# A change to a kernel

A Trainium2 kernel in Tile. Each change is traced through the code before it is run; then its result is given, and at the end why.

## The inputs

From the reference program:

~~~python
D_MODEL = 1024
BATCH = 1
SEQ = 256
DEPTH = 1
N_MIXERS = 2
EPS = 1e-6
ATT_Q_HEADS = 16
ATT_KV_HEADS = 4
ATT_GROUP = ATT_Q_HEADS // ATT_KV_HEADS
ATT_HEAD_DIM = 64
WINDOW = 128
ATT_BLOCK = 128
REL_BUCKETS = 32
REL_MAX_DIST = 128
RET_HEADS = 4
RET_QK_DIM = D_MODEL // RET_HEADS
RET_V_DIM = 2 * RET_QK_DIM
RET_CHUNK = 128
ROPE_BASE = 10000.0
FFN_HIDDEN = -(-8 * D_MODEL // (3 * 256)) * 256
DEPTH_2 = 2
GRID_W = 64
CTX_LEN = 256
LN_EPS = 1e-5
HEAD_DIM = 64
N_HEADS_A = D_MODEL // (2 * HEAD_DIM)
V_DIM = 2 * HEAD_DIM
QK_W = N_HEADS_A * 2 * HEAD_DIM
V_W = N_HEADS_A * V_DIM
ATTN_OUT = V_W
ATTN_SCALE = HEAD_DIM ** -0.5
Q_BLOCK = 128
ROPE_AXIS_PAIRS = HEAD_DIM // 4
CHUNK = 128
SGU_GROUPS = 4
SGU_W = D_MODEL // 2
SGU_GC = SGU_W // SGU_GROUPS
AB_IN = 2 * QK_W + V_W + 2 * SGU_W
AB_OUT = ATTN_OUT + SGU_W
AB_SPLITS = [QK_W, 2 * QK_W, 2 * QK_W + V_W, 2 * QK_W + V_W + SGU_W]
POOL_WINDOWS = (2, 4, 8, 16)
N_POOL_GROUPS = len(POOL_WINDOWS)
P_HEADS = 8
def setup_inputs(seed=0):
    out = dict(first_inputs(seed))
    for name, value in second_inputs(seed + 1).items():
        if name != "x":
            out[name + "_2"] = value
    return out
def setup_inputs(seed=0):
    import zlib
    import numpy as np
    out = dict(_drawn_inputs(seed))
    spreads = {}
    factors = {'att_sink': 64.0,
     'mix_norm_pre': 3.535,
     'mix_norm_post': 2.702,
     'ffn_norm_post': 3.246,
     'ada_b_2': 2.995,
     'diff_lam_2': 5.476,
     'diff_norm_g_2': 23.652,
     'sgu_ln_g_2': 22.225,
     'sgu_ln_b_2': 45.488,
     'sgu_b_2': 7.431,
     'pool_scale_2': 4.878}
    for name, (base, spread) in spreads.items():
        noise = np.random.default_rng([zlib.crc32(name.encode()), seed]).standard_normal(out[name].shape)
        drawn = base * np.exp(spread * noise) if base else spread * noise
        out[name] = __import__('jax').numpy.asarray(drawn.astype(out[name].dtype))
    for name, factor in factors.items():
        out[name] = (out[name] * factor).astype(out[name].dtype)
    return out
~~~

## The kernel

This version passes the check below. Parts that the changes do not touch are left out, as marked.

~~~python
# ... lines 1 to 3 stand in the diff
import concourse.bass as bass
import concourse.tile as tile
from concourse import mybir
from concourse._compat import with_exitstack
F32 = mybir.dt.float32
F32R = mybir.dt.float32r
F16 = mybir.dt.float16
I32 = mybir.dt.int32
U32 = mybir.dt.uint32
AF = mybir.ActivationFunctionType
OP = mybir.AluOpType
AX = mybir.AxisListType.X
P = 128
D = 1024
KD = 8
NTOK = 256
FFT = 22
EPS = 1e-6
LN_EPS = 1e-5
ALPHA = 4.0 ** 0.25
LAM_INIT = 0.8 - 0.6 * math.exp(-0.3 * 0)
NEG = -3.0e38
GSC = 16384.0
PAIRS = [(a, 16 // (a + 1)) for a in range(16)]
NCAND = sum(n for _, n in PAIRS)
C_MPRE, C_MPOST, C_FPRE, C_FPOST = 0, 8, 16, 24
C_AB1, C_CC, C_AB2 = 32, 80, 88
C_LNG, C_LNB = 184, 216
C_DNG, C_SGUB, C_PSC = 248, 249, 253
NCOLS = 261
K_ID, K_REV, K_COS, K_SIN, K_CAND = 0, 128, 256, 384, 512
NK = 512 + 64
LOOK = 2
class _Weights:
    def __init__(self, plan, load, split):
        self.plan, self.load, self.split = plan, load, split
        self.raw, self.parts = {}, {}
        self.loaded = self.done = self.used = 0
    def load_to(self, n):
        while self.loaded < min(n, len(self.plan)):
            self.raw[self.loaded] = self.load(self.plan[self.loaded][1])
            self.loaded += 1
    def split_to(self, n):
        while self.done < min(n, len(self.plan)):
            self.load_to(self.done + 1)
            r = self.raw.pop(self.done)
            self.parts[self.done] = self.split(r, self.plan[self.done][2])
            self.done += 1
            self.load_to(self.done + LOOK)
    def ahead(self, n):
        self.split_to(self.used + n)
    def use(self, key, look=LOOK):
        assert self.plan[self.used][0] == key, (self.plan[self.used][0], key)
        self.split_to(self.used + 1 + look)
        w = self.parts.pop(self.used)
        self.used += 1
        return w
def _plan(t):
    p = [(("q", j), t["att_q"][j], None) for j in range(8)]
    p += [(("o", k), t["att_o"][k], "big" if k >= 8 - O_TAIL else None) for k in range(8)]
    for j in range(FFT):
# ... lines 65 to 71 stand in the diff
            p += [(("pi", k), t["pool_in"][k], "pool" if k == 0 else None) for k in range(8)]
            p += [(("pg", k), t["pool_grp"][k], "big") for k in range(2)]
            p += [(("po", k), t["pool_out"][k], BIG[k % 2] if k >= 8 - TAIL else None) for k in range(8)]
        p += [(("wn", li, k), t["wn"][li, k], "pool" if k == 0 else None) for k in range(8)]
        p += [(("wq", li, g), t["wq"][li, g - 8], "pool" if g in Q_POOL else None) for g in range(8, 16)]
        def u(a, b):
            return [(("u", li, e), t["u"][li, e], None) for e in range(a, b)]
        def v(a, b):
            return [(("v", li, e), t["v"][li, e], BIG[e % 2] if e >= P - TAIL else None) for e in range(a, b)]
        p += u(0, 112) + v(0, 16) + u(112, 128) + v(16, 128)
    return p
TAIL = 4
# ... lines 84 to 94 stand in the diff
@with_exitstack
def tile_two_blocks(ctx: ExitStack, tc: tile.TileContext, t: dict, taps=None):
    nc = tc.nc
    ctx.enter_context(nc.allow_non_contiguous_dma(reason="bias table and small rows"))
    taps = taps or {}
    const = ctx.enter_context(tc.tile_pool(name="const", bufs=1))
    p_t4 = ctx.enter_context(tc.tile_pool(name="t4", bufs=4))
    p_raw = ctx.enter_context(tc.tile_pool(name="raw", bufs=5))
    p_hi = ctx.enter_context(tc.tile_pool(name="hi", bufs=3))
    p_lo = ctx.enter_context(tc.tile_pool(name="lo", bufs=3))
    p_h = ctx.enter_context(tc.tile_pool(name="hT", bufs=1))
    p_big = ctx.enter_context(tc.tile_pool(name="big", bufs=7))
    p_s1 = ctx.enter_context(tc.tile_pool(name="s1", bufs=5))
    p_sm = ctx.enter_context(tc.tile_pool(name="sm", bufs=16))
    p_c8 = ctx.enter_context(tc.tile_pool(name="c8", bufs=6))
    p_pk = ctx.enter_context(tc.tile_pool(name="pk", bufs=1))
    ps_mm = ctx.enter_context(tc.tile_pool(name="mm", bufs=8, space=bass.MemoryType.PSUM))
    p_dr = ctx.enter_context(tc.tile_pool(name="dr", bufs=1, space=bass.MemoryType.DRAM))
    ctx.enter_context(tc.manual_schedule())
    adma = nc.scalar.dma_start
    vec, act, pool, pe, dma = nc.vector, nc.scalar, nc.gpsimd, nc.tensor, nc.sync.dma_start
    def tap(name, src, view=None):
        if name in taps:
            dma(out=taps[name] if view is None else view(taps[name]), in_=src)
    def tap_acc(name, acc):
        if name in taps:
            for i in range(4):
                y = s1(512)
                vec.tensor_copy(out=y, in_=acc[i])
                tap(name, y, lambda a, i=i: a[i // 2 * P:i // 2 * P + P, i % 2 * 512:i % 2 * 512 + 512])
    def mm(shape):
        n = int(np.prod(shape[1:]))
        v = ps_mm.tile([P, 512], F32, tag="mm", name="mm")[:, 0:n]
        return v.rearrange("p (a b) -> p a b", b=shape[2]) if len(shape) == 3 else v
    def t4(n=1024, dt=F32):
        b = p_t4.tile([P, 1024], F32, tag="t4", name="t4")
        return (b if dt == F32 else b.bitcast(dt))[:, 0:n]
    def s1(n=256, dt=F32):
        return p_s1.tile([P, 512], dt, tag="s1", name="s1")[:, 0:n]
    def sm(n):
        return p_sm.tile([P, 16], F32, tag="sm", name="sm")[:, 0:n]
    def c8():
        return p_c8.tile([P, 8], F32, tag="c8", name="c8")
    def big(dt=F32):
        return p_big.tile([P, 4096], dt, tag="big", name="big")
    def big_T(dt, n=16):
        b = big(dt).rearrange("p (k n) -> p k n", n=NTOK)
        return [b[:, i * n:(i + 1) * n, :] for i in range(16 // n)]
    def hT_tiles():
        return (p_h.tile([P, KD, NTOK], F32R, tag="hTh", name="hTh"),
                p_h.tile([P, KD, NTOK], F32R, tag="hTl", name="hTl"))
    def chunks_of(x):
        return [x[:, i // 2, (i % 2) * 512:(i % 2) * 512 + 512] for i in range(4)]
    def load(src):
        r = p_raw.tile([P, 1024], F32, tag="raw", name="raw")
        dma(out=r, in_=src)
        return r
    def hilo(src, hi, lo, eng=None):
        act.activation(out=hi, in_=src, func=AF.Copy)
        (eng or vec).tensor_tensor(out=lo, in0=src, in1=hi.bitcast(F32), op=OP.subtract)
    spare = []
    def split(r, eng):
        if eng and "big" in eng:
            if not spare:
                b = big(F32R).rearrange("p (z c) -> p z c", z=4)
                spare.extend([(b[:, 0], b[:, 1]), (b[:, 2], b[:, 3])])
            hi, lo = spare.pop(0)
        else:
            hi = p_hi.tile([P, 1024], F32R, tag="hi", name="hi")
            lo = p_lo.tile([P, 1024], F32R, tag="lo", name="lo")
        hilo(r, hi, lo, pool if eng and "pool" in eng else vec)
        return hi, lo
    W = _Weights(_plan(t), load, split)
    def mm3(out, parts):
        n = len(parts)
        for i, (sh, sl, mh, ml) in enumerate(parts):
            pe.matmul(out, lhsT=sh, rhs=mh, start=(i == 0), stop=False)
            pe.matmul(out, lhsT=sh, rhs=ml, start=False, stop=False)
            pe.matmul(out, lhsT=sl, rhs=mh, start=False, stop=(i == n - 1))
    def gemm_t(out, w, hT):
        wh, wl = [x.rearrange("p (k c) -> p k c", c=P) for x in w]
        mm3(out, [(wh[:, k, :], wl[:, k, :], hT[0][:, k, :], hT[1][:, k, :]) for k in range(KD)])
    def gemm_n(acc, sT, w, first, last, halves=(0, 1)):
        (sh, sl), (wh, wl) = sT, w
        cs = [slice(c * 512, c * 512 + 512) for c in range(2)]
        for hf in halves:
            o = acc[hf * 2:hf * 2 + 2]
            tk = slice(hf * P, hf * P + P)
            for c in range(2):
                pe.matmul(o[c], lhsT=sh[:, tk], rhs=wh[:, cs[c]], start=first, stop=False)
            for c in range(2):
                pe.matmul(o[c], lhsT=sh[:, tk], rhs=wl[:, cs[c]], start=False, stop=False)
            for c in range(2):
                pe.matmul(o[c], lhsT=sl[:, tk], rhs=wh[:, cs[c]], start=False, stop=last)
    def ramp(left, tail):
        if tail < TAIL:
            return LOOK if left > tail else left
        return min(left + NEXT - 1, LOOK + max(0, tail + 4 - left))
    def gemm_rows(acc, sTs, keys, first=True, pumps=0, tail=2):
        n = len(sTs)
        for k in range(n - tail):
            gemm_n(acc, sTs[k], W.use(keys[k], ramp(n - k, tail)), first and k == 0, False)
            pump(pumps)
        return [(sTs[k], W.use(keys[k], ramp(n - k, tail))) for k in range(n - tail, n)]
# ... lines 199 to 219 left out
    def pump(n):
        while n > 0 and pending:
            try:
                next(pending[0])
# ... lines 224 to 229 left out
    def ada(w, row, mod, bcol, chunks, group=8, loaded=None, also=None):
        chunks = list(chunks)
        nxt = None if loaded else load(w[chunks[0]])
        for i, j in enumerate(chunks):
# ... lines 234 to 239 left out
            todo = [(r, row, mod)]
            if also:
                todo.insert(0, (also[2], *also[:2]))
            for o, c, m in todo:
# ... lines 244 to 247 left out
            if j % group == group - 1:
                s = slice(j - group + 1, j + 1)
                for o, c, m in todo:
                    vec.tensor_tensor(out=m[:, s], in0=m[:, s], in1=cols[:, bcol + s.start:bcol + s.stop], op=OP.add)
            yield
    def ada_pe(groups, pieces=None, defer=False):
        todo = [(g, q) for g in groups for q in range(4)]
        got = list(pieces or ())
        last = None
        for i, (g, q) in enumerate(todo):
            while not pieces and len(got) < min(i + 3, len(todo)):
                got.append(load(t["ada1n"][todo[len(got)]]))
# ... lines 260 to 351 left out
    def T_part(bs, fs, q, hf, sc, sh, dst, e1, e2, e3):
        f, tk = fs[q].rearrange("p (a b) -> p a b", b=NTOK), slice(hf * P, hf * P + P)
        for i in range(2):
# ... lines 355 to 357 left out
            elif e1:
# ... lines 359 to 384 left out
    def rms_rows(acc, row, hf):
        r = rms_scale(acc[hf * 2:hf * 2 + 2])
        y = [s1(512) for _ in range(2)]
# ... lines 388 to 435 left out
    def ln_last(acc, tail, grow, X, n, lgrow, lbrow, store):
        st_ = [new_stats() for _ in range(2)]
# ... lines 438 to 464 left out
    def ln_residual(acc, tail, grow, X, n, out, mid=None):
        st_ = [new_stats() for _ in range(2)]
# ... lines 467 to 495 left out
    def affine(X, n, lgrow, lbrow, engines):
        for i, (xc, nn) in enumerate(zip(chunks_of(X), chunks_of(n))):
# ... lines 498 to 528 left out
    W.load_to(W.used + 2)
# ... lines 530 to 553 left out
    acc = [mm([P, 512]) for _ in range(2)]
# ... lines 555 to 571 left out
    def ada_steps(n):
        for _ in range(n):
            next(first)
# ... lines 575 to 601 left out
    W.ahead(1)
    kv_mm(2)
    kv_mm(3)
    W.ahead(2)
    dma(out=kst[:, 256:], in_=t["kst"][:, 256:])
    dma(out=cols[:, C_AB2:], in_=t["cols"][:, C_AB2:])
    biases = [big()[:, 0:8 * 384].rearrange("p (h k) -> p h k", k=384) for _ in range(2)]
    bt = btab[:, :]
    for i in range(2):
        if i:
            W.load_to(W.used + 2)
        dma(out=biases[i], in_=bass.AP(tensor=bt.tensor, offset=bt.offset + 8 * i * 512,
                                       ap=[[1, P], [512, 8], [1, 384]]))
    def q_tile(j):
        b = mm([P, NTOK])
        gemm_t(b, W.use(("q", j), 1), hT)
# ... lines 618 to 635 left out
    def a_scores(j):
        kt, g = j // 4, j % 4
        b = [mm([P, 2, NTOK]) for _ in range(2)]
# ... lines 639 to 690 left out
    def o_tile(k):
        if k == 0:
            acc_o.extend(mm([P, 512]) for _ in range(4))
        gemm_n(acc_o, (oTh[:, k, :], oTl[:, k, :]), W.use(("o", k), 2), k == 0, False)
    for j in range(10):
# ... lines 696 to 704 left out
        W.ahead(1)
# ... lines 706 to 728 left out
    acc = acc_o
# ... lines 730 to 733 left out
    next(more)
# ... lines 735 to 740 left out
    for _ in range(2):
        next(more)
# ... lines 743 to 745 left out
    next(more)
    T_half(bs, N, 0)
    for _ in range(3):
        next(more)
# ... lines 750 to 759 left out
    for _ in more:
        pass
    T_last(bs, fs, out)
    W.ahead(2)
# ... lines 764 to 785 left out
    for j in range(FFT):
        b = mm([P, 2, NTOK])
        gemm_t(b[:, 0, :], W.use(("fi", j, 0)), hT)
# ... lines 789 to 794 left out
        gemm_t(b[:, 1, :], W.use(("fi", j, 1)), hT)
        prev = (j, b)
    ff_post(*prev)
    acc = [mm([P, 512]) for _ in range(4)]
    for k in range(FFT - 4):
# ... lines 800 to 803 left out
        gemm_n(acc, uT[k], W.use(("fo", k)), k == 0, False)
# ... lines 805 to 842 left out
    todo = []
    def do_next():
        if todo:
            todo.pop(0)()
    def ab_evac(gidx, o4):
        q4 = gidx % 2 * 4
        q5 = gidx % 2 * 512
        if gidx < 4:
            dst, off = (qT, 0) if gidx < 2 else (kT, 256)
# ... lines 852 to 859 left out
            todo.extend(steps[i] for i in ((0, 2, 1, 3) if gidx == 1 else range(4)))
            if gidx >= 2:
                todo.append(lambda: [ctx_copy(hf) for hf in range(2)])
                todo.append(lambda: [nat_T(rs[2 + hf], dst[:, q4:q4 + 4, hf * P:hf * P + P]) for hf in range(2)])
        elif gidx < 6:
            todo.insert(0, lambda: [act.activation(out=vA[:, (i + 2) % 4, q5:q5 + 512], in_=o4[i], func=AF.Copy)
                                 for i in range(4)])
        else:
            todo.append(lambda: [act.activation(out=(gu if gidx == 6 else gv)[:, hf, :], in_=o4[hf],
                                                func=AF.Gelu_apprx_tanh) for hf in range(2)])
    def ab_group(gidx, pumps=0, lead=0):
        kvg = 2 <= gidx < 6
        if not kvg:
            do_next()
# ... lines 874 to 884 left out
                    pe.matmul(o, lhsT=s[1][:, k, tk], rhs=wh[:, c], start=False, stop=(k == 7))
        ws = []
        for k2 in range(lead):
            ws.append(W.use(("ab", gidx, k2), 1))
            tile_mm(k2, ws[k2], csrc)
            yield
        o4.update({i: mm([P, 512]) for i in range(2)})
        srcs = [(hT, i, o4[i]) for i in range(2)]
        for k2 in range(4):
            if k2 < lead:
                tile_mm(k2, ws[k2], srcs)
            else:
                tile_mm(k2, W.use(("ab", gidx, k2)), csrc + srcs)
            for _ in range(len(o4) // 2):
                do_next()
            pump(int((k2 + 1) * pumps) - int(k2 * pumps))
            if k2 == 3:
                ab_evac(gidx, o4)
            yield
    def lam_prep():
        lamv = t4(256)
        dma(out=lamv, in_=t["diff_lam"].partition_broadcast(P))
        for i in range(2):
            vec.scalar_tensor_tensor(out=s1(64), in0=lamv[:, i * 128:i * 128 + 64], scalar=1.0,
                                     in1=lamv[:, i * 128 + 64:i * 128 + 128], op0=OP.mult, op1=OP.mult,
                                     accum_out=lam[:, i:i + 1])
        act.activation(out=lam[:, 0:2], in_=lam[:, 0:2], func=AF.Exp)
        vec.tensor_tensor(out=lam[:, 2:3], in0=lam[:, 0:1], in1=lam[:, 1:2], op=OP.subtract)
        vec.tensor_scalar(out=lam[:, 3:4], in0=lam[:, 2:3], scalar1=LAM_INIT, scalar2=-1.0, op0=OP.add, op1=OP.mult)
    iota2 = const.tile([P, P, 2], F16, name="iota2")
    cand16 = const.tile([P, 2, 8, 16], F16, name="cand16")
    rank16 = const.tile([P, 16, 16], F16, name="rank16")
    dng = const.tile([P, 1], F32, name="dng")
    vec.tensor_scalar(out=dng, in0=cols[:, C_DNG:C_DNG + 1], scalar1=1.0 - LAM_INIT, scalar2=None, op0=OP.mult)
    c1 = big_T(F32R)[0]
    cat = {}
    for i in range(4):
        cat[i] = (c1[:, i, :], c1[:, 8 + i, :])
        cat[8 + i] = (c1[:, 4 + i, :], c1[:, 12 + i, :])
    def gate_steps():
        sws = s1(512).rearrange("p (g c) -> p g c", c=P)
        dma(out=sws, in_=t["sgu_w"])
        ln = ccrow
        dma(out=ln, in_=t["sgu_ln"].partition_broadcast(P))
        yield
        for hf in range(2):
            mu, rs = ln_stats(gv[:, hf, :])
            vec.tensor_scalar(out=gv[:, hf, :], in0=gv[:, hf, :], scalar1=mu, scalar2=rs, op0=OP.subtract, op1=OP.mult)
            vec.tensor_tensor(out=gv[:, hf, :], in0=gv[:, hf, :], in1=ln[:, 0:512], op=OP.mult)
            vec.tensor_tensor(out=gv[:, hf, :], in0=gv[:, hf, :], in1=ln[:, 512:1024], op=OP.add)
            yield
        for hf in range(2):
            b = mm([P, 4, P])
            for g in range(4):
                pe.matmul(b[:, g, :], lhsT=sws[:, g, :], rhs=gv[:, hf, g * P:g * P + P], start=True, stop=True)
            for g in range(4):
                vec.scalar_tensor_tensor(out=gu[:, hf, g * P:g * P + P], in0=b[:, g, :],
                                         scalar=cols[:, C_SGUB + g:C_SGUB + g + 1],
                                         in1=gu[:, hf, g * P:g * P + P], op0=OP.add, op1=OP.mult)
            yield
        for g2 in range(2):
            b = mm([P, 2, NTOK])
            for i in range(2):
                g = g2 * 2 + i
                for hf in range(2):
                    pe.transpose(b[:, i, hf * P:hf * P + P], gu[:, hf, g * P:g * P + P], ident)
            s = slice(4 + g2 * 2, 6 + g2 * 2)
            hilo(b, c1[:, s, :], c1[:, 8 + s.start:8 + s.stop, :])
            yield
    hT = hT_tiles()
    groups = [ab_group(gidx, pumps, 2 * (gidx == AB_ORDER[0])) for gidx, pumps in zip(AB_ORDER, AB_PUMPS)]
    gemm_tail(acc, tail, 0)
    gemm_tail(acc, tail, 1)
    yr = rms_rows(acc, prow, 0)
    rms_residual(yr, X, 0)
    next(groups[0])
    bs = T_banks()
    T_half(bs, X, 0)
    yr = rms_rows(acc, prow, 1)
    rms_residual(yr, X, 1)
# ... lines 965 to 976 stand in the diff
            dma(out=iota_f, in_=t["iota"])
    vec.tensor_copy(out=cand16.rearrange("p z j k -> p (z j) k"), in_=cand_c[:, 0:16].unsqueeze(2).to_broadcast([P, 16, 16]))
    vec.tensor_copy(out=rank16, in_=cand_c[:, 16:32].unsqueeze(2).to_broadcast([P, 16, 16]))
    vec.tensor_copy(out=iota2, in_=iota_f.rearrange("p (i n) -> p i n", n=4)[:, :, 0:2])
    while len(todo) > KEEP:
        do_next()
    drain()
    def d_scores(u):
        h, hf = divmod(u, 2)
        e2 = t4()
        e = [e2[:, 0:512], e2[:, 512:1024]]
        ms, bk = [], []
        for m in range(2):
            b = mm([P, 512])
            pr = slice(64 * m, 64 * m + 64)
            pe.matmul(b, lhsT=qT[pr, h, hf * P:hf * P + P], rhs=kT[pr, h, :], start=True, stop=True)
            bk.append(b)
        mx = sm(2)
        for m in range(2):
            vec.tensor_reduce(out=mx[:, m:m + 1], in_=bk[m], axis=AX, op=OP.max)
        vec.tensor_scalar(out=mx, in0=mx, scalar1=-0.125, scalar2=None, op0=OP.mult)
        st["s", u] = e, bk, mx
    def d_exp(u):
        e, bk, mx = st.pop(("s", u))
        dn = sm(2)
        for m in range(2):
            act.activation(out=e[m], in_=bk[m], func=AF.Exp, bias=mx[:, m:m + 1], scale=0.125,
                           accum_out=dn[:, m:m + 1])
        st["e", u] = e, dn
    def d_scale(u):
        e, dn = st.pop(("e", u))
        rc = sm(2)
        vec.reciprocal(out=rc, in_=dn)
        vec.tensor_tensor(out=rc[:, 1:2], in0=rc[:, 1:2], in1=lam[:, 3:4], op=OP.mult)
        act.activation(out=e[1], in_=e[1], func=AF.Copy, scale=rc[:, 1:2])
        st["m", u] = e, rc
    def d_mix(u):
        e, rc = st.pop(("m", u))
        vec.scalar_tensor_tensor(out=e[0], in0=e[0], scalar=rc[:, 0:1], in1=e[1], op0=OP.mult, op1=OP.add)
        st["p", u] = e[0]
    def d_transpose(u):
        p = st.pop(("p", u))
        b = mm([P, 4, P])
        for s in range(4):
            pe.transpose(b[:, s, :], p[:, s * P:s * P + P], ident)
        aT = rp[u % 4].rearrange("p (s q) -> p s q", q=P)
        act.activation(out=aT, in_=b, func=AF.Copy)
        st["t", u] = aT
    def d_values(u):
        h, hf = divmod(u, 2)
        aT = st.pop(("t", u))
        if hf == 0:
            st["o", h] = mm([P, 4, P])
        ob = st["o", h]
        for s in range(4):
            pe.matmul(ob[:, hf, :], lhsT=aT[:, s, :], rhs=vA[:, s, h * P:h * P + P], start=(s == 0), stop=(s == 3))
    def d_squares(h):
        ob = st["o", h]
        ss = sm(2)
        for z in range(2):
            act.activation(out=s1(P), in_=ob[:, z, :], func=AF.Square, accum_out=ss[:, z:z + 1])
        st["q", h] = ss
    def d_rms(h):
        r = sm(2)
        rsqrt(r, st.pop(("q", h)), LN_EPS, 1.0 / P)
        st["r", h] = r
    def d_on(h):
        ob, r = st["o", h], st.pop(("r", h))
        on = s1()
        for z in range(2):
            vec.tensor_scalar(out=on[:, z * P:z * P + P], in0=ob[:, z, :], scalar1=r[:, z:z + 1], scalar2=None,
                              op0=OP.mult)
        st["n", h] = on
    def d_flip(h):
        on = st.pop(("n", h))
        b = st["o", h].rearrange("p a b -> p (a b)")[:, 256:512]
        for z in range(2):
            pe.transpose(b[:, z * P:z * P + P], on[:, z * P:z * P + P], ident)
    def d_out(h):
        b = st.pop(("o", h)).rearrange("p a b -> p (a b)")[:, 256:512]
        f = s1()
        act.activation(out=f, in_=b, func=AF.Copy, scale=dng)
        hilo(f, cat[h][0], cat[h][1])
    def at(u, first, step=2, n=8):
        h, odd = divmod(u - first, step)
        return h if not odd and 0 <= h < n else None
    acc = None
    c2 = big_T(F32R)[0]
# ... lines 1065 to 1080 stand in the diff
            d_scale(u - 1)
        if u < 16:
            d_scores(u)
        if at(u, 7) is not None:
            d_out(at(u, 7))
        if at(u, 6) is not None:
            d_on(at(u, 6))
        if 0 <= u - 1 < 16:
            d_mix(u - 1)
        if 0 <= u - 2 < 16:
            d_transpose(u - 2)
        if 0 <= u - 3 < 16:
            d_values(u - 3)
        if u < 16:
            d_exp(u)
        if at(u, 5) is not None:
            d_rms(at(u, 5))
        for _ in range((2, 2, 1, 1, 1, 1)[u - 16] if u >= 16 else 0):
            if acc is None:
                acc = [mm([P, 512]) for _ in range(4)]
            k = ab_out.pop(0)
            gemm_n(acc, cat[k], W.use(("abo", k), ramp(len(ab_out) + 1, TAIL)), k == 8, False)
        if at(u, 6) is not None:
            d_flip(at(u, 6))
    scsh = ln_fold(0, mod2)
    tail = gemm_rows(acc, [cat[k] for k in ab_out], [("abo", k) for k in ab_out], False, tail=TAIL)
    def peer(li, hT, zacc, mod, before_a, ada_next, after):
        A = {}
        qhb, scr = big(), big()
        qh = qhb.rearrange("p (g n) -> p g n", n=NTOK)
        sc_ = scr.rearrange("p (s g k) -> p s g k", g=16, k=P)
        keys = []
        for i in range(2):
            kt_ = t4()
            dma(out=kt_, in_=t["keys"][li][:, i * 1024:i * 1024 + 1024])
            keys.append(kt_.rearrange("p (g k) -> p g k", k=P))
        top_t = t4()
        tv = top_t[:, 0:512].rearrange("p (r k) -> p r k", k=16)
        ti = top_t[:, 512:1024].bitcast(U32).rearrange("p (r k) -> p r k", k=16)
        tops = {}
        pk16 = p_pk.tile([P, 2, NTOK // 2, 2, 2], F16, tag="pk16", name="pk16")
        def grp(g):
            return A[g].rearrange("p (i n) -> p i n", n=NTOK)
        def q_group(g):
            b = mm([P, NTOK])
            gemm_t(b, W.use(("wq", li, g)), hT)
            return b
        nat = big()[:, 0:2048].rearrange("p (s d) -> p s d", s=2)
        def q_flip(g):
            b = mm([P, NTOK])
            for hf in range(2):
                pe.transpose(b[:, hf * P:hf * P + P], nat[:, hf, g * P:g * P + P], ident)
            return b
        def q_evac(g, b):
            act.activation(out=qh[:, g, :], in_=b, func=AF.Copy)
        def s_group(g):
            b = mm([P, 2, P])
            for hf in range(2):
                pe.matmul(b[:, hf, :], lhsT=qh[:, g, hf * P:hf * P + P], rhs=keys[g // 8][:, g % 8, :],
                          start=True, stop=True)
            act.activation(out=sc_[:, :, g, :], in_=b, func=AF.Copy)
            fill_q.append((2.1, lambda: top16([(sc_[:, hf, g, :], tv[:, hf * 16 + g, :], ti[:, hf * 16 + g, :])
                                               for hf in range(2)])))
        def top16(rows):
            for o in (0, 8):
                for s, v, i in rows:
                    vec.max(out=v[:, o:o + 8], in_=s)
                for s, v, i in rows:
                    vec.max_index(out=i[:, o:o + 8], in_max=v[:, o:o + 8], in_values=s)
                if o == 0:
                    for s, v, i in rows:
                        vec.match_replace(out=s, in_to_replace=v[:, 0:8], in_values=s, imm_value=NEG)
        cs = qhb[:, 512:512 + 16 * NCAND].rearrange("p (h c) -> p h c", c=NCAND)
        dup = qhb[:, 0:512].bitcast(F16).rearrange("p (z h c d) -> p z h c d", z=2, c=16, d=2)
        pos, over = [qhb[:, o:o + 128].bitcast(F16) for o in (1536, 1664)]
        rk = qhb[:, 1792:2048].bitcast(F16).rearrange("p (z n) -> p z n", z=2)
        scr16 = scr.bitcast(F16)
        i12 = qhb[:, 3072:3584]
        gt = qhb[:, 3584:3840].rearrange("p (h k) -> p h k", k=16)
        def cands():
            tv4 = tv.rearrange("p (h z) k -> p h z k", z=2)
            tops["b"] = t4()
            off = 0
            for a in range(9):
                n = PAIRS[a][1] if a < 8 else 8
                x, y = ((tv4[:, :, 1, 0:n], tv4[:, :, 0, a:a + 1]) if a < 8 else (tv4[:, :, 0, 8:16], tv4[:, :, 1, 0:1]))
                vec.tensor_tensor(out=cs[:, :, off:off + n], in0=x, in1=y.to_broadcast([P, 16, n]), op=OP.add)
                off += n
        def bs_bp():
            b = tops["b"]
            return (b[:, 0:256].rearrange("p (h k) -> p h k", k=16),
                    b[:, 256:512].bitcast(U32).rearrange("p (h k) -> p h k", k=16))
        def best(h):
            bs, bp = bs_bp()
            top16([(cs[:, i, :], bs[:, i, :], bp[:, i, :]) for i in (h, h + 1)])
        def ranks(part):
            ends = scr16[:, 0:4096].rearrange("p (z j h k) -> p z j h k", z=2, j=8, k=16)
            if part == 0:
                vec.tensor_copy(out=dup.rearrange("p z h c d -> p h z c d"), in_=ti.rearrange("p (h z) c -> p h z c", z=2).unsqueeze(4).to_broadcast([P, 16, 2, 16, 2]))
            elif part == 1:
                vec.tensor_copy(out=pos, in_=bs_bp()[1].rearrange("p h k -> p (h k)"))
                vec.tensor_tensor(out=ends[:, 0], in0=pos.rearrange("p (h k) -> p h k", k=16).unsqueeze(1).to_broadcast([P, 8, 16, 16]),
                                  in1=cand16[:, 0].unsqueeze(2).to_broadcast([P, 8, 16, 16]), op=OP.is_ge)
            elif part == 2:
                vec.tensor_tensor(out=ends[:, 1], in0=ends[:, 0], in1=cand16[:, 1].unsqueeze(2).to_broadcast([P, 8, 16, 16]),
# ... lines 1186 to 1299 left out
        def a_tile(e):
            w = W.use(("u", li, e))
# ... lines 1302 to 1314 left out
        def w_pair(e2, room=None):
            w = grp(e2 // 8)[:, (e2 % 8) * 2:(e2 % 8) * 2 + 2, :]
            if room is None:
                wh, wl = [s1(512, F32R).rearrange("p (a n) -> p a n", n=NTOK) for _ in range(2)]
# ... lines 1319 to 1322 left out
        def v_tile(e, nxt=True):
            if ("w", e // 2) not in held:
                w_pair(e // 2)
            w = W.use(("v", li, e), ramp(P - e, TAIL))
# ... lines 1327 to 1332 left out
            if e < P - TAIL:
                gemm_n(acc, sT, w, e == 0, False)
                if e % 2 == 0 and held_next:
                    w_pair(held_next.pop())
                if e == P - TAIL - 1:
# ... lines 1338 to 1342 left out
        for k in range(2, 8):
            gemm_n(zacc, (hT[0][:, k, :], hT[1][:, k, :]), W.use(("wn", li, k)), False, k == 7)
        for i, (c, e) in enumerate(zip(chunks_of(nat), (act, vec, act, vec))):
# ... lines 1346 to 1376 left out
        acc = [mm([P, 512]) for _ in range(4)]
# ... lines 1378 to 1403 left out
    def early_rows(key, hT):
        zacc, held = [], []
        def rows(hf):
            if hf == 0:
                held.extend(W.use(key(k), 1 - k) for k in range(2))
                zacc.extend(mm([P, 512]) for _ in range(4))
            for k in range(2):
                gemm_n(zacc, (hT()[0][:, k, :], hT()[1][:, k, :]), held[k], k == 0, False, (hf,))
        return zacc, rows
    def layer_tail(li, acc, tail, grow, scsh, mod, xn, after, ada_next=None):
# ... lines 1414 to 1418 left out
        W.ahead(2)
# ... lines 1420 to 1422 left out
        acc, xn, grow, tail, out = peer(li, hT, zacc, mod, before_a, ada_next, after)
# ... lines 1424 to 1443 left out
    W.ahead(2)
# ... lines 1445 to 1451 left out
    acc = zacc
# ... lines 1453 to 1459 left out
    mb = [mm([P, 2, NTOK]) for _ in range(4)]
    act.activation(out=zc[2], in_=acc[2], func=AF.Copy)
    vec.tensor_copy(out=zc[3], in_=acc[3])
    W.ahead(5)
# ... lines 1464 to 1482 left out
    for q in range(2):
        wh, wl = [x.rearrange("p (g k e) -> p g k e", k=2, e=NTOK) for x in W.use(("pg", q), 1 - q)]
# ... lines 1485 to 1495 left out
    acc = [mm([P, 512]) for _ in range(4)]
    tail = gemm_rows(acc, [(gTh[:, k, :], gTl[:, k, :]) for k in range(8)], [("po", k) for k in range(8)], tail=TAIL)
# ... lines 1498 to 1506 left out
def _shape_constants():
# ... lines 1508 to 1518 left out
    first = np.cumsum([0] + [n for _, n in PAIRS[:8]])
# ... lines 1520 to 1536 left out
def _layout(i):
# ... lines 1538 to 1559 left out
    out["ab_in"] = i["ab_w_in_2"][0].reshape(4, 2, P, 8, 512).transpose(3, 0, 2, 1, 4).reshape(8, 4, P, 1024)
    out["ab_out"] = i["ab_w_out_2"][0].reshape(12, P, D)
# ... lines 1562 to 1575 left out
def kernel(**inputs):
    import concourse.bacc as bacc
    from concourse.bass_utils import run_bass_kernel_spmd
# ... lines 1579 to 1588 left out
~~~

## The check

Each version is built for the chip and then run in the instruction-level simulator with its race detector on. The run must end, and the outputs must be finite and agree with the reference within bounds. A version can fail by a data race, a semaphore race, a deadlock, NaN or inf, wrong values, a read of memory that it has not written, or a refusal by the build. The simulator fills memory that was never written with NaN and refuses most reads of bytes that still belong to an earlier tile. Tile gives a tile its slot at its first write; tiles of one tag take their slots in the order in which the code first writes them, while other ready work may be reordered; a deadlock over slots is found when the kernel is built.

## Change 1, to the kernel above

~~~diff
--- before.py
+++ after.py
@@ -1,3 +1,4 @@
+import itertools
 import math
 from contextlib import ExitStack
 import numpy as np
@@ -65,7 +66,7 @@
         p += [(("fi", j, z), t["ffn_in"][z * FFT + j], None) for z in range(2)]
     p += [(("fo", k), t["ffn_out"][k], None) for k in range(FFT)]
     for g in AB_ORDER:
-        p += [(("ab", g, k), t["ab_in"][g, k], "pool" if g == AB_ORDER[-1] else None) for k in range(4)]
+        p += [(("ab", g, k), t["ab_in"][g, k], None) for k in range(4)]
     p += [(("abo", k), t["ab_out"][k], BIG[AB_OUT_ORDER.index(k) % 2] if k in AB_OUT_ORDER[-TAIL:] else None) for k in AB_OUT_ORDER]
     for li in range(2):
         if li == 1:
@@ -84,11 +85,11 @@
 NEXT = 3
 O_TAIL = 2
 BIG = ("big", "big")
-AB_PUMPS = (1,) * 7 + (0,)
+AB_PUMPS = (1,) * 5 + (0,) * 3
 KEEP = 2
 ADA_AT = 36
-AB_ORDER = (2, 0, 6, 7, 3, 4, 5, 1)
-AB_OUT_ORDER = (8, 9, 10, 11, 0, 1, 2, 3, 4, 5, 6, 7)
+AB_ORDER = (2, 0, 3, 4, 5, 1, 6, 7)
+AB_OUT_ORDER = (0, 1, 2, 3, 4, 5, 8, 9, 10, 11, 6, 7)
 Q_POOL = (9, 12, 15)
 Q_ORDER = ((8,), (9, 0), (10, 1), (11, 2), (12, 3), (13, 4), (14, 5), (15, 6, 7), ())
 G_STEP = 1.4
@@ -965,12 +966,9 @@
     T_half(bs, X, 1)
     next(groups[0])
     T_out(bs, sc, sh, hT, "ab_hx")
-    for gidx, g in zip(AB_ORDER[:-1], groups):
+    for gidx, g in zip(AB_ORDER[:-3], groups):
         for _ in g:
             pass
-        if gidx == 7:
-            gate = gate_steps()
-            todo.extend([lambda: next(gate, None)] * 7)
         if gidx == 4:
             lam_prep()
             iota_f = t4(512)
@@ -1065,16 +1063,21 @@
     for i in range(4):
         cat[4 + i] = (c2[:, i, :], c2[:, 4 + i, :])
     ab_out = list(AB_OUT_ORDER)
+    beside = itertools.chain(*groups[-3:])
     for u in range(16 + 6):
         if u == 16:
             grow = row_pe(mod2[:, 16:24])
         if u == 7:
             while todo:
                 do_next()
-        if u < 4:
-            next(groups[-1])
-        elif u < 7:
-            do_next()
+        if u == 15:
+            gate = gate_steps()
+            todo.extend([lambda: next(gate, None)] * 7)
+        if u < 16 and u % 4 < 3:
+            next(beside)
+        else:
+            for _ in range(1 if u < 15 else 2):
+                do_next()
         if at(u, 5) is not None:
             d_squares(at(u, 5))
         if 0 <= u - 1 < 16:
~~~

### Trace

1. Hunks in order.
- `import itertools`: no buffer.
- `_plan`: the last ab group's splits lose "pool", so their `lo` subtract moves from GpSimd to VectorE. Tags `hi` and `lo` are unchanged.
- `AB_PUMPS`: five ones, three zeros. `AB_ORDER` becomes (2, 0, 3, 4, 5, 1, 6, 7). `AB_OUT_ORDER` becomes (0..5, 8..11, 6, 7).
- The group loop runs `AB_ORDER[:-3]` = (2, 0, 3, 4, 5). The `gate_steps()` creation is removed there.
- The u loop gains `beside`, which chains groups 1, 6, 7. The gate is created at u = 15, and `do_next` gets a new schedule. This touches qT, gu, gv, c1, the `mm` tag (8 banks), `s1` and `acc`.
- One line is not changed: `gemm_n(acc, cat[k], ..., k == 8, False)`.

2. Weight plan order. Does `W.use` still meet its assert? The plan follows `AB_ORDER` and `AB_OUT_ORDER`, and the groups are consumed in the same order.
- `next(beside)` runs at u = 0,1,2, 4,5,6, 8,9,10, 12,13,14, which is 12 calls.
- Each of the three groups has lead 0 and yields 4 times, so the chain supplies exactly 12 steps.
- Group 1 runs at u = 0,1,2,4, group 6 at u = 5,6,8,9, and group 7 at u = 10,12,13,14.
- All ab keys are used before the first "abo" use at u = 16. The assert holds and there is no StopIteration.

3. qT heads 4..7. Group 1 writes them through `todo` steps, queued by `ab_evac` at u = 4.
- `d_scores(8)` is the first read of head 4.
- Group 6 makes `do_next` calls at u = 5 (entry plus one) and u = 6, and `if u == 7: while todo` flushes the rest.
- The writes are therefore traced by u = 7, before the read at u = 8.
- kT, vA and `lam` come from groups 2, 3, 4, 5, which still run before the loop. The one leftover, within the two that `KEEP` allows, is taken at u = 0 by group 1's entry `do_next`, before `d_scores(0)`.

4. gu and gv.
- The group 6 evacuation is appended at u = 9 and run at group 7's entry `do_next()` at u = 10.
- The group 7 evacuation is appended at u = 14. That step's `do_next` came before it, so it is still queued at u = 15.
- At u = 15 seven gate steps are appended, and two `do_next` calls run: the gv Gelu and gate step 1 (the DMAs).
- u = 16 runs the two layer-norm steps, u = 17 the two matmul steps, and u = 18 the two transpose steps. The last of these writes `c1[:, 4:8]` and `c1[:, 12:16]`, which is `cat[8..11]`.
- Gate has 1+2+2+2 = 7 yields, so all steps run by u = 18.

5. Readiness of `cat[k]` against the pops (2,2,1,1,1,1).
- u = 16 takes k = 0,1; u = 17 takes 2,3; u = 18 takes 4; u = 19 takes 5; u = 20 takes 8; u = 21 takes 9.
- `d_out(h)` runs at u = 7+2h, so h = 4 at u = 15 and h = 5 at u = 17, both ahead of their use. `cat[8]` is written at u = 18 and read at u = 20.
- The remainder is [10, 11, 6, 7], four entries equal to `TAIL`. These are the "big" splits, and `gemm_rows` has n − tail = 0. `cat[6]` is written at u = 19 and `cat[7]` at u = 21. No unwritten SBUF is read here.

6. The start flag. Is the first matmul into `acc` still the one with `start`?
- The flag is `k == 8`. Before the change, 8 was the first pop; now it is the seventh, at u = 20.
- k = 0..5 run with `first=False`, so no matmul into the four fresh banks has `start`.
- At k = 8, `pe.matmul(o[c], ..., start=first)` fires on each full 512-column, 128-partition bank. The Trainium skill, "PSUM — Partial Sum Buffer", states that `first_mm` clears the bank's bits and overwrites. The six products of heads 0..5 are discarded on every schedule.
- The final sum holds only k = 8, 9, 10, 11, 6, 7, which is half of the contraction. The output of this projection is wrong with certainty.

7. What do k = 0..5 do before that? The same page states that a matmul without `first_mm` adds where the bit is set and overwrites where it is clear.
- Each `acc` tile gets its slot at this first write. The bank was used by earlier tiles of tag `mm`: score banks, transposes and `ob`.
- Full-bank score matmuls and fp32 transposes leave bits set on the columns they wrote. The matmul at k = 0 then adds onto bytes of an earlier tile.
- The simulator follows the written-bits and refuses a read of bytes that belong to an earlier tile. Whether it counts the accumulate as such a read is not shown by the printed lines.
- If it refuses, the run stops at u = 16, before any output. If not, the stale values are finite results of earlier matmuls and are overwritten at k = 8, leaving the fault of step 6.

8. PSUM slots with eight banks. Does the longer overlap deadlock?
- A beside group with gidx 1, 6 or 7 is not `kvg` and holds two banks.
- The attention stages per trip hold two score banks from `d_scores(u)` to `d_exp(u)`, one transpose bank released at once by the copy, and `ob`, live from u = 3+2h to u = 7+2h.
- At most two `ob` tiles are live, since `d_out(h)` is traced before `d_values` opens h+2 in the same trip.
- Middle trip u = 9: 2 (group) + 2 (scores) + 1 + 2 = 7. At u = 10, group 7's entry evacuates group 6 before its own banks are written, so the count stays at 7.
- u = 15 frees group 7's banks first. At u = 16, `acc` takes 4, `ob` 2 and the transpose 1, and the scores are gone: 7.
- u = 17: gate takes one bank per step, each released by its own VectorE readers, giving 4 + 2 + 1, with the transpose bank as an eighth. u = 18 and later are the same or lower.
- `row_pe` and the group 1 rope steps are left out, so their banks cannot be counted. The printed lines fit.

9. The `s1` tag (5 slots). `sws` is live from u = 15 to u = 17. Beside it sit `on` (written and flipped in the same trip), `f`, and the Square scratch tiles, which are short-lived. That stays under five. `gu` and `gv` are read later than before, which lengthens their lives into the allocation of `c2` and the "big" splits in the 7-slot `big` pool. Their allocation lines are left out, so that total cannot be formed.

10. The engine change in `split` is a VectorE `tensor_tensor` on SBUF operands starting at partition 0, with an F32R output: legal. The removed gate block takes no hand-written wait with it, as Tile derives the semaphores from tile accesses.

11. Weighing. The certain fault is the stale `k == 8`, which drops six of twelve partial products and gives finite wrong values. Earlier in time, the start-less matmul at k = 0 adds onto an earlier tile's PSUM bytes. That add is a write by TensorE whose result is later overwritten, and a refusal of it rests on simulator behaviour not shown, so it ranks as possible. A slot deadlock in `big` or `mm` is possible and unproven. The forecast is a failure by wrong values, with a refused stale PSUM read as the main alternative.

Verdict before the run: it gives wrong values (chance of passing: 2 in 100).

### Result

The version read memory that it had not written, or went out of bounds.

~~~text
RuntimeError: Attempt to read data for psum tensor mm_5330 (id: 207) accessed memory that's potentially conflicting with
  - mm_5259 (line 128, id: 202)
~~~

## Trying a fix

Step 7 found the refusal and step 6 its source. The message's `mm_5330` fits a fresh `acc` bank, likely first written without `start` at k = 0; `mm_5259` is the earlier tile of its slot. A repair must tie `start` to the first entry of `AB_OUT_ORDER`.

~~~diff
--- before.py
+++ after.py
@@ -1103,5 +1103,5 @@
                 acc = [mm([P, 512]) for _ in range(4)]
             k = ab_out.pop(0)
-            gemm_n(acc, cat[k], W.use(("abo", k), ramp(len(ab_out) + 1, TAIL)), k == 8, False)
+            gemm_n(acc, cat[k], W.use(("abo", k), ramp(len(ab_out) + 1, TAIL)), k == AB_OUT_ORDER[0], False)
         if at(u, 6) is not None:
             d_flip(at(u, 6))
~~~

With the patch, k = 0 starts all four banks of `acc` and every later product, k = 8 included, adds to them. No bank or tile is added. What remains is what the early stop hid: `ccrow` now holds the gate's rows across `row_pe` at u = 16, whose lines are left out, and the `big` and `s1` totals cannot be fully formed. Slot deadlocks are found at build, which was passed, so a pass is likely. Chance of passing: 85 in 100.

The patched version passed the check.

The pass confirms that tying `start` to `AB_OUT_ORDER[0]` removes the refused read and that the new schedule fits its slots and gives right values in the check; the patched version was not run on a chip. The patch cures the fault, adds no order and gives up no part of the change. The concern over `ccrow` and `row_pe` at u = 16 was a guess at left-out lines, and the run shows no fault there.

## Why change 1 failed

The Trainium skill, "PSUM — Partial Sum Buffer", gives the rule: a matmul without `first_mm` adds where the written-bit is set, and an add needs the old bytes. Before the change the line was safe because `AB_OUT_ORDER` began with 8.

On a chip. The stale sum would be overwritten at u = 20, where the start of k = 8 also discards the products of k = 0..5. By that page, 6 of 12 terms are lost with no error.

The trace in hindsight. Step 7 reached the cause, then left open whether the accumulate counts as a read. Step 11 called the add "a write by TensorE whose result is later overwritten" and ranked the refusal as possible. An add takes in the old value, and the check refuses reads of an earlier tile's bytes. The refusal deserved to rank first, since it comes at u = 16, four trips before k = 8.

The dropped terms of step 6 come from the same line, and the patched version, which changes that line alone, passed. The slot deadlock that step 11 kept as possible in `big` or `mm` did not occur either.

Steps 2, 3 and 5 hold. Step 4 is loose about `c1`: the last transpose step alone writes `c1[:, 6:8]` and `c1[:, 14:16]`, and the step before it writes the rest. Both run at u = 18, so the timing stands.

To carry over. When the order of an accumulation group changes, check that `start` is tied to the first matmul issued and not to a fixed index. A first matmul without start into a recycled PSUM bank that has not been zeroed for the new tile reads the earlier tile's bytes wherever the written-bit is set, and the check refuses that before any wrong sum shows.
